# A change to a kernel

A Trainium2 kernel in raw Bass. Each change is traced through the code before it is run; then its result is given, and at the end why.

## The inputs

From the reference program:

~~~python
D_MODEL = 1024
BATCH = 1
SEQ = 1024
DEPTH = 1
DEC_BATCH = 8
DEC_SEQ = 4
PAST_LEN = 2048
PAGE_SIZE = 128
EXPAND = 2
D_MIX = EXPAND * D_MODEL
D_ATTN = D_MIX // 2
D_CONV = D_MIX - D_ATTN
HEAD_DIM = 64
N_HEADS = D_ATTN // HEAD_DIM
N_KV = 2
HPG = N_HEADS // N_KV
D_KV = N_KV * HEAD_DIM
BLK = 64
N_SEL = 16
WINDOW = 512
CMP_HID = 2 * HEAD_DIM
CONV_W = 3
N_BUCKETS = 32
MAX_DIST = 128
Q_BLOCK = 128
EPS = 1e-6
NEG = -1e30
PROJ_SIZES = (D_ATTN, D_KV, D_KV, D_KV, D_KV, D_KV, D_KV, 3 * N_HEADS, D_CONV, D_CONV, D_CONV, D_MIX)
D_IN = sum(PROJ_SIZES)
kernel_name = "hymba_nsa_shortconv_adaln_step"
_drawn_inputs = setup_inputs
def setup_inputs(seed: int = 0) -> dict:
    key = jax.random.key(seed)
    ks = jax.random.split(key, 32)
    n_pages = PAST_LEN // PAGE_SIZE
    n_used = DEC_BATCH * n_pages
    n_pool = n_used + n_used // 4
    win_buf = min(WINDOW, PAST_LEN)
    def nrm(k, shape, s=1.0):
        return s * jax.random.normal(k, shape, jnp.float32)
    page_table = jax.random.permutation(ks[0], n_pool)[:n_used].reshape(DEC_BATCH, n_pages).astype(jnp.int32)
    kv_page = (DEPTH, n_pool, PAGE_SIZE, N_KV, HEAD_DIM)
    kv_win = (DEPTH, DEC_BATCH, win_buf, N_KV, HEAD_DIM)
    return {
        "x_prompt": nrm(ks[1], (BATCH, SEQ, D_MODEL)),
        "x_sample": nrm(ks[2], (DEC_BATCH, DEC_SEQ, D_MODEL)),
        "cache_k_cmp": nrm(ks[3], kv_page),
        "cache_v_cmp": nrm(ks[4], kv_page),
        "cache_k_slc": nrm(ks[5], kv_page),
        "cache_v_slc": nrm(ks[6], kv_page),
        "cache_k_win": nrm(ks[7], kv_win),
        "cache_v_win": nrm(ks[8], kv_win),
        "state_conv": nrm(ks[9], (DEPTH, DEC_BATCH, CONV_W - 1, D_CONV)),
        "page_table": page_table,
        "c_prompt": nrm(ks[10], (BATCH, D_MODEL)),
        "c_sample": nrm(ks[11], (DEC_BATCH, D_MODEL)),
        "ada_w": nrm(ks[12], (DEPTH, D_MODEL, 3 * D_MODEL), 0.5 * D_MODEL ** -0.5),
        "ada_b": nrm(ks[13], (DEPTH, 3 * D_MODEL), 0.02),
        "norm_g": 1.0 + nrm(ks[14], (DEPTH, D_MODEL), 0.02),
        "w_in": nrm(ks[15], (DEPTH, D_MODEL, D_IN), D_MODEL ** -0.5),
        "cmp_pe_k": nrm(ks[16], (DEPTH, BLK, HEAD_DIM), 0.1),
        "cmp_w1_k": nrm(ks[17], (DEPTH, BLK * HEAD_DIM, CMP_HID), (BLK * HEAD_DIM) ** -0.5),
        "cmp_w2_k": nrm(ks[18], (DEPTH, CMP_HID, HEAD_DIM), CMP_HID ** -0.5),
        "cmp_pe_v": nrm(ks[19], (DEPTH, BLK, HEAD_DIM), 0.1),
        "cmp_w1_v": nrm(ks[20], (DEPTH, BLK * HEAD_DIM, CMP_HID), (BLK * HEAD_DIM) ** -0.5),
        "cmp_w2_v": nrm(ks[21], (DEPTH, CMP_HID, HEAD_DIM), CMP_HID ** -0.5),
        "conv_w": nrm(ks[22], (DEPTH, CONV_W, D_CONV), 0.5),
        "w_out": nrm(ks[23], (DEPTH, D_MIX, D_MODEL), D_MIX ** -0.5),
        "rel_bias": nrm(ks[24], (N_BUCKETS, N_HEADS), 0.5),
        "final_g": 1.0 + nrm(ks[25], (D_MODEL,), 0.02),
    }
def setup_inputs(seed=0):
    import zlib
    import numpy as np
    out = dict(_drawn_inputs(seed))
    spreads = {}
    factors = {'cache_k_cmp': 4.714,
     'cache_v_cmp': 3.38,
     'cache_k_slc': 7.066,
     'cache_v_slc': 6.008,
     'cmp_pe_k': 8.0,
     'cmp_pe_v': 8.0,
     'rel_bias': 3.376,
     'final_g': 2.803}
    for name, (base, spread) in spreads.items():
        noise = np.random.default_rng([zlib.crc32(name.encode()), seed]).standard_normal(out[name].shape)
        drawn = base * np.exp(spread * noise) if base else spread * noise
        out[name] = __import__('jax').numpy.asarray(drawn.astype(out[name].dtype))
    for name, factor in factors.items():
        out[name] = (out[name] * factor).astype(out[name].dtype)
    return out
~~~

## The kernel

This version passes the check below. Parts that the changes do not touch are left out, as marked.

~~~python
from contextlib import ExitStack
import concourse.bass as bass
from concourse import mybir
ALU = mybir.AluOpType
ACT = mybir.ActivationFunctionType
AX = mybir.AxisListType
F32 = mybir.dt.float32
F32R = mybir.dt.float32r
I32 = mybir.dt.int32
P = 128
D = 1024
S = 1024
# ... lines 13 to 18 left out
PAST, PAGE, WIN, BLK = 2048, 128, 512, 64
NH, NG, HD = 16, 2, 64
# ... lines 21 to 23 left out
NPB = S // BLK
# ... lines 25 to 36 left out
CB = 2 * P + NPB + 1
# ... lines 38 to 40 left out
def build(nc: "bass.Bass", x_prompt, x_sample, cache_k_cmp, cache_v_cmp, cache_k_slc, cache_v_slc, cache_k_win,
# ... lines 42 to 51 left out
    def sem(name):
        return ctx.enter_context(nc.semaphore(name))
# ... lines 54 to 59 left out
    with ctx:
        PS = ctx.enter_context(nc.psum_tensor("PS", [P, 8, 512], F32))
# ... lines 62 to 80 left out
        kcp = sb("kcp", [P, NG, 2 * NPB], F32R)
# ... lines 82 to 155 left out
        ksh, ksl = (sb(n, [P, NG, NPB + S], F32R, c4) for n in ("ksh", "ksl"))
# ... lines 157 to 167 left out
        cs = [sb(f"cs{i}", [P, 4, NPB], cx=c4) for i in range(2)]
# ... lines 169 to 177 left out
        near = sb("near", [P, NH, 2 * P], cx=c4)
        xq[0] = near[:, :, :].rearrange("p (a b) c -> p a (b c)", a=2)
        fac = sb("fac", [P, 2, 2, P], cx=c4)
        sb("apart", [P, 24], cx=c4)
        before = sb("before", [P, NSB, NSB], cx=c4)[0:64, :, :]
# ... lines 183 to 212 left out
        kwb.append(sb("kwb2", [P, NWIN, DKV], cx=c5))
        knt = sb("knt", [P, 2, SAMP], cx=c5)
        wtab = sb("wtab", [P, NWIN, P], cx=c5)
        bmask = sb("bmask", [P, 4, P], cx=c5)
        sb("apart5", [P, 3 * S + 64], cx=c5)
        kt5 = [sb(f"kt5{i}", [P, NSEL + NWIN, P], cx=c5) for i in range(2)]
        vb = [sb(f"vb{i}", [P, NSEL, DKV], cx=c5) for i in range(4)]
        vwb = [sb(f"vwb{i}", [P, NWIN, DKV], cx=c5) for i in range(4)]
        pt5 = sb("pt5", [P, NSEL + NWIN + 3, P], cx=c5)
        gt, eq = (pt5[0:64, 8 * i:8 * i + 8, :].rearrange("p a (b c) -> p (a b) c", c=NSB) for i in range(2))
        kb = [kb0, kb1, sb("kb2", [P, NSEL, DKV], cx=c5)]
        cm = sb("cm", [P, 4, NSB], cx=c5)
        pn = sb("pn", [P, 4, NSB], cx=c5)
        o5 = sb("o5", [P, P], cx=c5)
        imp = sb("imp", [P, NSB], cx=c5)
        rank = sb("rank", [P, NSB], cx=c5)
        out64 = sb("out64", [P, NSB], cx=c5)
        n5 = sb("n5", [P, 2, 4], cx=c5)
        r5 = sb("r5", [P, 2, 2], cx=c5)
        rc5 = sb("rc5", [P, 2, 4], cx=c5)
        i5 = sb("i5", [P, 2], cx=c5)
        sb("apart6", [P, 64], cx=c5)
        s5.append(sb("s51", [P, SEL + WN], cx=c5))
        c5.close()
        c6 = ExitStack()
        weights(7, c6)
        yo = sb("yo", [P, D], cx=c6)
        sb("apart7", [P, 1152], cx=c6)
        mr = sb("mr", [P, 16, P], cx=c6)
        mh = sb("mh", [P, 16, P], F32R, c6)
        ml = sb("ml", [P, 16, P], F32R, c6)
        for j in (10, 11, 12, 13, 14, 15):
            weights(j, c6)
        gbc = sb("gbc", [P, D], cx=c6)
        fgb = sb("fgb", [P, D], cx=c6)
        gate4, final4, x4 = (sb(n, [P, 256], cx=c6) for n in ("gate4", "final4", "x4"))
        fold = sb("fold", [P, P], cx=c6)
        sb("apart13", [P, 64], cx=c6)
        weights(8, c6)
        sb("apart9", [P, 576], cx=c6)
        xf = [sb(f"xf{i}", [P, D], cx=c6) for i in range(2)]
        s6 = sb("s6", [P, 4], cx=c6)
        yf = sb("yf", [P, D], cx=c6)
        sb("apart10", [P, 712], cx=c6)
        weights(9, c6)
        c6.close()
        const_ld, c_ld, row_st, rel_ld = sem("const_ld"), sem("c_ld"), sem("row_st"), sem("rel_ld")
        adaw_ld = [sem(f"adaw_ld{i}") for i in range(4)]
        ct_pe, ct_dve, ada_mm, ada_ev, ada_t, ada_col = (sem(n) for n in
            ("ct_pe", "ct_dve", "ada_mm", "ada_ev", "ada_t", "ada_col"))
        x_ld = [sem(f"x_ld{i}") for i in range(2)]
        x_ms, x_act, x_n, x_t, h_ev, h_hi, h_lo = (sem(n) for n in ("x_ms", "x_act", "x_n", "x_t", "h_ev", "h_hi", "h_lo"))
        wk_ld, wk_hi, wk_lo, kv_mm, kv_ev = (sem(n) for n in ("wk_ld", "wk_hi", "wk_lo", "kv_mm", "kv_ev"))
        dch, pch = sem("dch"), sem("pch")
        wr_ld = [sem(f"wr_ld{i}") for i in range(2)]
        w_hi, w_lo, p2_mm = sem("w_hi"), sem("w_lo"), sem("p2_mm")
        p2_ev = [sem(f"p2_ev{i}") for i in range(2)]
        q_hi, y_rdy, tail_rdy, tail_t, tail_ev = (sem(n) for n in
            ("q_hi", "y_rdy", "tail_rdy", "tail_t", "tail_ev"))
        ych_st, zab_st, q_st = sem("ych_st"), sem("zab_st"), sem("q_st")
        tb_mm, tb_ev, tb_rel = sem("tb_mm"), sem("tb_ev"), sem("tb_rel")
        out_st, xz = sem("out_st"), sem("xz")
        nout = [0]
        idx_ld, idx_a, idx_b, kc_st = sem("idx_ld"), sem("idx_a"), sem("idx_b"), sem("kc_st")
        xq_ld = [sem(f"xq_ld{i}") for i in range(4)]
        xp_ld = [sem(f"xp_ld{i}") for i in range(4)]
        w2_ld, x3_t, x3_mm, pe_rdy, hs_rdy, c3_mm, c3_hi, c3_ev = (sem(n) for n in
            ("w2_ld", "x3_t", "x3_mm", "pe_rdy", "hs_rdy", "c3_mm", "c3_hi", "c3_ev"))
        xe = [sem(f"xe{i}") for i in range(2)]
        c4_ld, kt_t, kt_hi, kt_lo, nr_rdy, sg_rdy, pad0 = (sem(n) for n in
            ("c4_ld", "kt_t", "kt_hi", "kt_lo", "nr_rdy", "sg_rdy", "pad0"))
        s_mm, m_rdy, mc_rdy, e_done, ec_done, r_rdy, sel_ev, mix_rdy, f_rdy, c_pool, c_rd, t_mm, pt_act, pv_mm, r_ev = (sem(n) for n in
            ("s_mm", "m_rdy", "mc_rdy", "e_done", "ec_done", "r_rdy", "sel_ev", "mix_rdy", "f_rdy", "c_pool", "c_rd", "t_mm", "pt_act", "pv_mm", "r_ev"))
        q_ld = [sem(f"q_ld{i}") for i in range(4)]
        za_ld = [sem(f"za_ld{i}") for i in range(2)]
        mix_st = [sem(f"mix_st{i}") for i in range(2)]
        c5_ld, g_st, gr_ld = sem("c5_ld"), sem("g_st"), sem("gr_ld")
        kg_ld = [sem(f"kg_ld{i}") for i in range(3)]
        vg_ld = [sem(f"vg_ld{i}") for i in range(4)]
        kw_ld = [sem(f"kw_ld{i}") for i in range(3)]
        vw_ld = [sem(f"vw_ld{i}") for i in range(4)]
        q5_rdy, nbn_rdy, t5, ev5, ev5d, pick_mm, pick_rdy, e5c, s5_mm, s5_ev, m5, e5, b5_rd, o5_mm, o5_cp, ot_t, mix5_rdy, mix5_st, kn_t, kn_ev = (
            sem(n) for n in ("q5_rdy nbn_rdy t5 ev5 ev5d pick_mm pick_rdy e5c s5_mm s5_ev m5 e5 b5_rd o5_mm o5_cp ot_t mix5_rdy mix5_st kn_t kn_ev".split()))
        wo_ld = list(zip(xp_ld + q_ld, [384, 384, 64, 64] + [128] * 4))
        mr_ld = [sem(f"mr_ld{i}") for i in range(2)]
        xf_ld = [sem(f"xf_ld{i}") for i in range(2)]
        c6_ld, wo_hi, wo_lo, m_hi, m_lo, y_mm, y_ev, y_sum, y_act, y_ms, y_out, y_st, yl_st = (
            sem(n) for n in "c6_ld wo_hi wo_lo m_hi m_lo y_mm y_ev y_sum y_act y_ms y_out y_st yl_st".split())
        wo_used, wo_whole, NJ = pick_mm, pick_rdy, 12
        def early(pq):
            return (range(0), range(0, 3), range(3, 5), range(5, 16))[pq]
        def wo_landed(j):
            x, base = wo_ld[j % 8]
            return x, base + (32 if j < 8 else 32 + 16)
        NU = 32
        NI = 2 * NU
        def unit(u):
            return u // 8, TILE_ORDER[u % 8]
        def head_of(u, h):
            return 8 * (h // 2) + 2 * (u // 8) + h % 2
        def pairs(t):
            return t.rearrange("p (g j) -> p g j", g=NG)
        def tiles_of(w):
            i = unit(w // 2)[1]
            return i + 1 if w % 2 == 0 else min(i + 1, 5) + 1
        def keys_of(w):
            k = (tiles_of(w) - w % 2) * P
            return k, {5: [384, 256], 6: [256, 512], 7: [384, 512], 8: [512, 512]}.get(k // P, [k])
        def first_key(w):
            return 0 if w % 2 else NPB
        def joined(u):
            return unit(u)[1] % 4 != 3
        def score_start(w):
            k, parts = keys_of(w)
            if len(parts) > 1:
                return 512 - parts[0]
            return NPB if w % 2 == 0 and joined(w // 2) else 0
        score_bank, score_prior, at, held_by = [], [], 0, {}
        for n in range(4 * NI):
            two = keys_of(n // 4)[0] > (384 if n % 8 == 7 and not joined(n // 8) else 512)
            at = (at + at % 2) % 4 if two else at
            banks = (at, at + 1) if two else (at,)
            score_bank.append(at)
            score_prior.append(max(held_by.get(b, -1) for b in banks))
            held_by.update((b, n) for b in banks)
            at = (at + len(banks)) % 4
        def cmp_bank(n):
            return score_bank[n] + (keys_of(n // 4)[0] > 384)
        def score_cols(b0, w):
            k, lo = keys_of(w)[0], score_start(w)
            return PS[:, b0:b0 + 2, :].rearrange("p a b -> p (a b)")[:, lo:lo + k] if lo + k > 512 else PS[:, b0, lo:lo + k]
        tile0 = [0]
        for w in range(NI):
            tile0.append(tile0[-1] + tiles_of(w))
        def slots(w):
            n = tiles_of(w)
            cuts = [(n * q + 2) // 4 for q in range(5)]
            return [range(cuts[q], cuts[q + 1]) for q in range(4)]
        def factors_of(w):
            return w + 1 + w // 2
        ring0 = [0]
        for w in range(NI):
            ring0.append(ring0[-1] + tiles_of(w) + w % 2)
        def ring(w, t):
            return ring0[w] + w % 2 + t
        def turn_bank(c):
            return (4, 5, 7)[c % 3]
        def turned(c):
            return pt_act, c + 1
        keys_by_dve = [False] * 3 + [True, False] * 3 + [True]
        by_dve = [False] * 26 + keys_by_dve + [False] * 6 + keys_by_dve + [False] * 6 + [False, True] * 3
        pair, third = [6, 7], [6, 7, 4]
        group_bank = []
        for n, banks in ((10, third), (10, pair), (6, pair), (10, third), (6, pair), (10, third), (6, pair), (6, third)):
            group_bank += [banks[m % len(banks)] for m in range(n)]
        group_prior = [max([m for m in range(n) if group_bank[m] == group_bank[n]], default=-1) for n in range(64)]
        def keys_turned(b, win):
            return 10 * (b // 2) + 6 * max(0, b // 2 - 1) + 5 * (b % 2) + (5 if win else 4)
        def copied(n):
            return (ev5d if by_dve[n] else ev5), sum(x == by_dve[n] for x in by_dve[:n + 1])
        class Chain:
            def __init__(self, eng, s):
                self.eng, self.s, self.n = eng, s, 0
            def link(self, ins):
                self.n += 1
                ins.then_inc(self.s, 1)
                self.eng.wait_ge(self.s, self.n)
        w3 = w_in.rearrange("l (k p) c -> p (l k) c", p=P)
        ada3 = ada_w.rearrange("l (k p) c -> p (l k) c", p=P)
        xp = x_prompt.rearrange("b (t p) c -> p (b t) c", p=P)
        xs = x_sample.rearrange("b t c -> (b t) c")
        def wcol(j, kind):
            if kind == QQ:
                return [(64 * j, 64), (512 + 64 * j, 64)]
            if kind == ZA:
                return [(O_Z + 64 * j, 64), (O_Z + 512 + 64 * j, 64)]
            return [({CC: O_C, HC: O_H, BC: O_B, ZC: O_Z + D}[kind] + P * j, P)]
        def tile_at(s):
            return (s - 1) % NTT
        def tokens_at(s):
            return slice(S, TOK) if s == 0 else slice((s - 1) * P, s * P)
# ... lines 394 to 399 left out
        def _(sp):
# ... lines 401 to 430 left out
            def load_rows(c, r):
                rows_, pe_ = ((p_kc, cmp_pe_k), (p_vc, cmp_pe_v))[c]
                for g in range(NG):
                    for e in range(2):
                        sp.dma_start(xp4[c][32 * r:32 * r + NPB, :, g, 64 * e:64 * e + 64],
                                     flat(rows_, (2 * r + e) * DKV + HD * g, [(BLK * DKV, NPB), (8 * DKV, 8), (1, HD)])).then_inc(xp_ld[c], 16)
                    sp.dma_start(xp4[c][32 * r + NPB:32 * r + NPB + 1, :, g, :], flat(pe_, 2 * r * HD, [(0, 1), (8 * HD, 8), (1, P)])).then_inc(xp_ld[c], 16)
# ... lines 438 to 471 left out
            sp.dma_start(edge[:, 0:P], k_edge).then_inc(c4_ld, 16)
            sp.dma_start(anyc[:, :], k_any).then_inc(c4_ld, 16)
# ... lines 474 to 476 left out
            sp.dma_start(near[:, :, :], flat(rowd, P - 1, [(XW - 1, P), (P * XW, NH), (1, 2 * P)])).then_inc(c4_ld, 16)
# ... lines 478 to 612 left out
        def _(po):
            chain = Chain(po, pch)
            chain.link(po.memset(relx[32:33, :], NEG))
# ... lines 616 to 703 left out
            po.memset(vcp[:, :, :], 0.0).then_inc(pad0, 1)
            for r in range(3):
                ins = po.memset(prc[r][:, :, :], 0.0)
            ins.then_inc(pad0, 1)
            po.wait_ge(sg_rdy, 2)
# ... lines 709 to 714 left out
            def first(u):
                w, i = 2 * u + 1, unit(u)[1]
                r, n = w % 3, 2 * i + 2
                if u >= 3:
                    po.wait_ge(t_mm, ring0[w - 2])
                    po.memset(prc[r][:, :, 0:NPB], 0.0)
                po.wait_ge(c_rd, u + 1)
                po.tensor_tensor(cs[u % 2][:, :, 0:n], cs[u % 2][:, :, 0:n], ext(nm[:, r, 4:8], (0, n)), ALU.subtract).then_inc(mc_rdy, 1)
# ... lines 723 to 726 left out
            def widen(w):
                u = w // 2
                i, c0_, a = unit(u)[1], head_of(u, 0), 1 + w % 2
# ... lines 730 to 736 left out
            def gate_o(u):
                m = mixs[u % 2]
                po.wait_ge(r_ev, u + 1)
                po.tensor_tensor(m[:, :, :], m[:, :, :], ow[:, :, :], ALU.add).then_inc(pch, 1)
                chain.n += 1
                po.wait_ge(za_ld[u % 2], 16 * (u // 2 + 1))
                po.wait_ge(pch, chain.n)
# ... lines 744 to 770 left out
            chain.link(po.memset(wtab[:, :, :], 0.0))
            chain.link(po.tensor_tensor(wtab[:, :, 96:128], wtab[:, :, 96:128], nb[:, :].rearrange("p (c i) -> p i c", i=NWIN), ALU.subtract))
            po.tensor_tensor(wtab[:, :, 0], wtab[:, :, 0], wedge[:, :], ALU.add).then_inc(pad0, 1)
# ... lines 774 to 795 left out
        def _(pe):
# ... lines 797 to 898 left out
            def turn(c, t):
                q, n = t // 16, 64 * c + t
                if t % 16 == 0:
                    pe.wait_ge(xq_ld[q], 32 * (c + 1))
                if t == 0:
                    pe.wait_ge(xp_ld[c], 384)
                if n == 3:
                    pe.wait_ge(p2_ev[1], 24)
                if n >= 4:
                    pe.wait_ge(xe[t % 2], n // 2 - 1)
                col = slice(t % 16 * DKV, (t % 16 + 1) * DKV)
                if t % 8 == 0:
                    for g in range(NG):
                        pe.transpose(PS[:, 0, 2 * P + P * g:3 * P + P * g], xp4[c][:, t // 8, g, :], ident[:, :])
                pe.transpose(PS[:, t % 4, 0:P], xq[q][:, 0, col], ident[:, :])
                pe.transpose(PS[:, t % 4, P:2 * P], xq[q][:, 1, col], ident[:, :]).then_inc(x3_t, 1)
            def pair(c, m):
                for e in (0, 1):
                    pe.wait_ge(xe[e], 32 * c + m + 1)
                for g in range(NG):
                    ins = pe.matmul(PS[:, 4 + g, 0:CB], w1[c][:, m, :], xt[m // 4 % 2][:, m % 4, g, :], start=(m == 0), stop=(m == 31))
                ins.then_inc(x3_mm, 1)
            def turn_keys(f):
                if f >= 2:
                    pe.wait_ge(kt_lo, 4 * (f - 1))
                if f == 3:
                    pe.wait_ge(c3_ev, 2)
                    pe.wait_ge(c3_hi, 1)
                a, half = f // 2, f % 2
                col = (C_KS, C_KW)[a]
                for q in range(4):
                    ins = pe.transpose(PS[:, 6 + f % 2, q * P:(q + 1) * P], kvt[:, 4 * half + q, col:col + DKV], ident[:, :])
                ins.then_inc(kt_t, 1)
            turn(0, 0)
            turn(0, 1)
            pe.wait_ge(xp_ld[2], 64)
            for m in range(32):
                if m in (1, 9, 17):
                    turn_keys(m // 8)
                if m < 31:
                    turn(0, 2 * m + 2)
                    turn(0, 2 * m + 3)
                pair(0, m)
            turn(1, 0)
            turn(1, 1)
            pe.wait_ge(w2_ld, 64)
            pe.wait_ge(kt_lo, 12)
            pe.wait_ge(hs_rdy, 1)
            for g in range(NG):
                pe.matmul(PS[64 * g:64 * g + 64, 6, 0:2 * P], w2[0][:, 0:64], hs3[:, g, 0:2 * P], start=True, stop=True)
            for g in range(NG):
                ins = pe.matmul(PS[:, 7, NPB * g:NPB * g + NPB], w2[0][:, :], hs3[:, g, 2 * P:2 * P + NPB], start=True, stop=True)
            ins.then_inc(c3_mm, 1)
            pe.wait_ge(xp_ld[3], 64)
            for m in range(32):
                if m == 5:
                    turn_keys(3)
                if m < 31:
                    turn(1, 2 * m + 2)
                    turn(1, 2 * m + 3)
                pair(1, m)
            def scores(w, h):
                u, n, g = w // 2, 4 * w + h, h // 2
                i = unit(u)[1]
                if h == 0:
                    pe.wait_ge(q_ld[u % 4], 16 * (u // 4 + 1))
                if score_prior[n] >= 0:
                    pe.wait_ge(e_done, score_prior[n] + 1)
                b0 = score_bank[n]
                q = qb[u % 4][:, h, :]
                kh, kl = (ksh, ksl) if w % 2 == 0 else (kwh, kwl)
                k, parts = keys_of(w)
                a = (i + 1) * P - k
                for c, m in enumerate(parts):
                    x, y = 0 if c else score_start(w), a + first_key(w)
                    end = x + m
                    if w % 2 == 0 and c == 0 and joined(u):
                        x, y = x - NPB, y - NPB
                    pe.matmul(PS[:, b0 + c, x:end], q, kh[:, g, y:y + end - x], start=True, stop=False)
                    ins = pe.matmul(PS[:, b0 + c, x:end], q, kl[:, g, y:y + end - x], start=False, stop=True)
                    a += m
                if w % 2 and h == 3 and not joined(u):
                    for hh in range(4):
                        c0_ = 384 + 2 * NPB * hh
                        ins = pe.matmul(PS[:, cmp_bank(n), c0_:c0_ + 2 * NPB], qb[u % 4][:, hh, :], kcp[:, hh // 2, :], start=True, stop=True)
                ins.then_inc(s_mm, 1)
            def turn_p(w, t):
                c = ring(w, t)
                if t == 0:
                    pe.wait_ge(e_done, 4 * w + 4)
                if w % 2 and t == tiles_of(w) - 1:
                    pe.wait_ge(c_pool, w // 2 + 1)
                if c >= 3:
                    pe.wait_ge(*turned(c - 3))
                if w % 2 and t == tiles_of(w) - 1:
                    pe.transpose(PS[:, turn_bank(c), 0:P], prc[w % 3][:, :, :].rearrange("p h n -> p (h n)"), ident[:, :]).then_inc(t_mm, 1)
                    return
                for h in range(4):
                    ins = pe.transpose(PS[:, turn_bank(c), h * P:(h + 1) * P], pr[w % 3][:, h, t * P:(t + 1) * P], ident[:, :])
                ins.then_inc(t_mm, 1)
            def turn_factors(u):
                c = ring0[2 * u + 1]
                pe.wait_ge(f_rdy, 2 * u + 2)
                if c >= 3:
                    pe.wait_ge(*turned(c - 3))
                for a in range(2):
                    for j in range(2):
                        ins = pe.transpose(PS[:, turn_bank(c), P * (2 * a + j):P * (2 * a + j) + P], wide[:, a, j, :], ident[:, :])
                ins.then_inc(t_mm, 1)
            def values(w, t):
                tc, u = tile0[w] + t, w // 2
                i = unit(u)[1]
                pe.wait_ge(*turned(ring(w, t)))
                cmp_ = w % 2 == 1 and t == tiles_of(w) - 1
                if w % 2 == 0 and t == 0 and u:
                    pe.wait_ge(r_ev, u)
                if w % 2 and t == 0:
                    pe.wait_ge(sel_ev, u + 1)
                if cmp_:
                    for j in range(2):
                        for g in range(NG):
                            ins = pe.matmul(PS[64 * g:64 * g + 64, 6, P * j:P * j + P], vcp[:, 2 * g + j, :], pt[tc % NPT5][:, 0, :], start=True, stop=True)
                    ins.then_inc(pv_mm, 1)
                    return
                a = 2 * P * (w % 2)
                for g in range(NG):
                    if w % 2:
                        v = kvt[:, max(0, i - 4) + t, C_VW + HD * g:C_VW + HD * g + HD]
                    else:
                        v = kvt[:, t, C_VS + HD * g:C_VS + HD * g + HD]
                    ins = pe.matmul(PS[64 * g:64 * g + 64, 6, a:a + 2 * P], v, pt[tc % NPT5][:, 2 * g:2 * g + 2, :].rearrange("p j c -> p (j c)"), start=(t == 0), stop=(t == tiles_of(w) - 1 - w % 2))
                ins.then_inc(pv_mm, 1)
            pe.wait_ge(kt_lo, 16)
            for h in range(4):
                scores(0, h)
            pe.wait_ge(hs_rdy, 2)
# ... lines 1035 to 1037 left out
            for h in range(4):
                ins = pe.matmul(PS[32 * h:32 * h + NPB, 4, 0:64], hs3[:, h // 2, 2 * P:2 * P + NPB], w2[1][:, 0:64], start=True, stop=True)
# ... lines 1040 to 1142 left out
            def pair_values(pq):
# ... lines 1144 to 1155 left out
                for n, both in enumerate(zip(value_ops(0), value_ops(1))):
# ... lines 1157 to 1160 left out
                    for b2, (x, a, v) in enumerate(both):
# ... lines 1162 to 1188 left out
            for tt in range(NTT - 1):
                n, b0 = rows_of(tt), 2 * (tt % 4)
                if tt >= 4:
                    pe.wait_ge(y_ev, tt - 3)
                for k in range(16):
# ... lines 1194 to 1199 left out
                    for a, b in ((mh, woh), (mh, wol), (ml, woh)):
                        for c in range(2):
                            ins = pe.matmul(PS[0:n, b0 + c, :], a[:, k, 0:n], b[k][:, 512 * c:512 * c + 512],
# ... lines 1203 to 1230 left out
        def _(act):
# ... lines 1232 to 1240 left out
            def kv_evac(s, c):
                m = 2 * s + c
                act.wait_ge(kv_mm, m + 1)
                cols = slice(c * KV0, c * KV0 + (KV0, KV1)[c])
                act.activation(kvt[:, s - 1, cols], PS[:, KVB[m % 4], 0:(KV0, KV1)[c]], ACT.Copy).then_inc(kv_ev, 1)
# ... lines 1246 to 1304 left out
            for j in range(8):
# ... lines 1306 to 1310 left out
                if j == 1:
                    act.activation(sg[:, 0:8, :], kvt[:, 0:8, C_G:C_G + 3 * NH], ACT.Sigmoid).then_inc(sg_rdy, 1)
                    act.activation(sg[0:SAMP, 8, :], kvs[0:SAMP, C_G:C_G + 3 * NH], ACT.Sigmoid).then_inc(sg_rdy, 1)
            def key_high(f, k):
                a, half, g, r = f // 2, f % 2, k // 2, k % 2
                act.wait_ge(kt_t, f + 1)
                act.activation((ksh, kwh)[a][64 * r:64 * r + 64, g, first_key(a) + 512 * half:first_key(a) + 512 * half + 512], PS[64 * g:64 * g + 64, 6 + f % 2, :], ACT.Copy).then_inc(kt_hi, 1)
# ... lines 1318 to 1325 left out
            for c in range(2):
                for m in range(32):
# ... lines 1328 to 1339 left out
                    if c == 0 and m == 28:
                        act.wait_ge(c4_ld, 32)
# ... lines 1342 to 1344 left out
                if c == 0:
                    act.wait_ge(c3_mm, 1)
                    act.activation(ksh[:, :, 0:NPB], PS[:, 7, 0:2 * NPB].rearrange("p (g n) -> p g n", g=NG), ACT.Copy)
                    act.activation(kcp[:, :, 0:NPB], PS[:, 7, 0:2 * NPB].rearrange("p (g n) -> p g n", g=NG), ACT.Copy).then_inc(c3_hi, 1)
            def exps(w, h):
                n, u = 4 * w + h, w // 2
                i = unit(u)[1]
                act.wait_ge(m_rdy, n + 1)
# ... lines 1353 to 1355 left out
                b0, r = score_bank[n], w % 3
                act.activation(pr[r][:, h, 0:k], score_cols(b0, w), ACT.Exp, scale=-1.0, bias=nm[:, r, h:h + 1], accum_out=rsum[:, r, h:h + 1]).then_inc(e_done, 1)
            def exp_first(u):
# ... lines 1359 to 1361 left out
                act.activation(prc[r][:, :, 0:2 * i + 2], cs[u % 2][:, :, 0:2 * i + 2], ACT.Exp, scale=-1.0).then_inc(ec_done, 1)
# ... lines 1363 to 1377 left out
            for w in range(2):
                for h in range(4):
                    exps(w, h)
                if w == 0:
                    act.wait_ge(c3_mm, 2)
                    act.wait_ge(pad0, 1)
                    for h in range(4):
                        own = slice(32 * h, 32 * h + NPB)
# ... lines 1386 to 1479 left out
        def _(dve):
            chain = Chain(dve, dch)
            link = chain.link
# ... lines 1483 to 1485 left out
            link(dve.tensor_scalar(scale1[:, :], vcol[:, :, 30], 1.0, None, ALU.add))
            dve.wait_ge(rel_ld, 64)
            dve.tensor_tensor(relx[0:32, :], relx[0:32, :], rel31[:, :], ALU.subtract).then_inc(tb_rel, 1)
            def normed(tt):
# ... lines 1490 to 1492 left out
                dve.tensor_scalar(ms[0:n, one], ssq[0:n, one], 1.0 / D, EPS, ALU.mult, ALU.add).then_inc(x_ms, 1)
# ... lines 1494 to 1507 left out
            both = PS[:, 0, 0:144].rearrange("p (k c) -> p k c", c=9)
            link(dve.tensor_tensor(scA[:, :, :], both[:, 8:16, :], ext(scale1[:, :], (0, 9)), ALU.add))
            link(dve.tensor_tensor(scA[:, :, :], scA[:, :, :], ext(vcol[:, :, 9], (0, 9)), ALU.mult))
            dve.tensor_tensor(scB[:, :, :], both[:, 0:8, :], ext(vcol[:, :, 29], (0, 9)), ALU.add).then_inc(ada_col, 1)
            dve.wait_ge(ada_col, 1)
            for tt in range(NTT):
                if tt == 8:
# ... lines 1515 to 1518 left out
                    dve.scalar_tensor_tensor(idxc[:, :], pgc[:, :], 2, ext(bass.AP(pidx[:, 0:1].tensor, pidx[:, 0:1].offset, [list(pidx[:, 0:1].ap[0])]), (0, 2)), ALU.mult, ALU.add).then_inc(idx_b, 1)
                    dve.wait_ge(idx_b, 1)
                    for q in range(4):
                        ins = dve.tensor_scalar(idxq[:, :, q], idxc[:, :], 4, q, ALU.mult, ALU.add)
                    ins.then_inc(idx_b, 1)
                    dve.scalar_tensor_tensor(idxs[:, :], pgs[:, :], 8, ext(bass.AP(pidx[:, 1:2].tensor, pidx[:, 1:2].offset, [list(pidx[:, 1:2].ap[0])]), (0, NB)), ALU.mult, ALU.add).then_inc(idx_b, 1)
# ... lines 1525 to 1528 left out
                if tt == 0:
# ... lines 1530 to 1532 left out
                    dve.tensor_tensor(out, out, ext(scB[:, :, 1:9], (0, TS)), ALU.add).then_inc(h_ev, 1)
                else:
                    for k in range(KC):
                        src = PS[:, bank + k // 4, P * (k % 4):P * (k % 4) + P]
                        ins = dve.tensor_scalar(h32[:, k, :], src, scA[:, k, 0:1], scB[:, k, 0:1], ALU.mult, ALU.add)
                        if k < KC - 1:
                            ins.then_inc(dch, 1)
                            chain.n += 1
                    dve.wait_ge(dch, chain.n)
# ... lines 1542 to 1557 left out
            def ev(j, kind):
# ... lines 1559 to 1561 left out
                if kind == HC:
# ... lines 1563 to 1576 left out
                    for r in (1, 0):
                        link(dve.scalar_tensor_tensor(yy[:, 0:S], uu[:, r:r + S], vcol[:, j, 10 + r:11 + r], yy[:, 0:S], ALU.mult, ALU.add))
                        link(dve.scalar_tensor_tensor(ys, us[:, :, r:r + TS], vcol[:, j, 10 + r:11 + r], ys, ALU.mult, ALU.add))
# ... lines 1580 to 1600 left out
            for j in range(8):
# ... lines 1602 to 1604 left out
                        split(jn, kn, j == 0 and kind == 0)
                    ev(j, kind)
                    if j == 2 and kind == 3:
                        dve.wait_ge(g_st, 16)
                        dve.memset(xp4[0][:, :, :, :], 0.0).then_inc(xz, 1)
                if j == 1:
                    dve.wait_ge(ada_mm, 2 * KC)
                    dve.wait_ge(c_ld, 48)
                    for c in range(4):
                        at = slice(256 * c, 256 * c + 256)
                        dve.tensor_tensor(gate[:, at], PS[32 * c:32 * c + 9, 7, 0:256], gate[:, at], ALU.add).then_inc(ada_ev, 1)
            def key_low(f, k):
                a, half, g, r = f // 2, f % 2, k // 2, k % 2
                rr, cols = slice(64 * r, 64 * r + 64), slice(first_key(a) + 512 * half, first_key(a) + 512 * half + 512)
                kh, kl = ((ksh, ksl), (kwh, kwl))[a]
                dve.wait_ge(kt_hi, 4 * f + 4)
                dve.tensor_tensor(kl[rr, g, cols], PS[64 * g:64 * g + 64, 6 + f % 2, :], f32(kh[rr, g, cols]), ALU.subtract).then_inc(kt_lo, 1)
            for c in range(2):
                for m in range(32):
                    n = 32 * c + m
                    dve.wait_ge(x3_t, 2 * n + 1)
                    if n == 4:
                        dve.wait_ge(q_st, 16 * 32)
                        dve.wait_ge(out_st, nout[0])
                    if n >= 8:
                        dve.wait_ge(x3_mm, n - 7)
                    if m % 4 == 0:
                        if n >= 8:
                            dve.wait_ge(x3_mm, n - 4)
                        dve.tensor_copy(xt[m // 4 % 2][:, :, :, 2 * P:CB].rearrange("p r g b -> p g r b"),
                                        PS[:, 0, 2 * P:4 * P].rearrange("p (g r b) -> p g r b", g=NG, b=32)[:, :, :, 0:NPB + 1])
                    for g in range(NG):
                        ins = dve.tensor_copy(xt[m // 4 % 2][0:64, m % 4, g, 0:2 * P], PS[64 * g:64 * g + 64, (2 * m) % 4, 0:2 * P])
                    ins.then_inc(xe[0], 1)
                    if c == 0 and m % 2 and m >= 11:
                        if m < 31:
                            key_low((m - 11) // 8, (m - 11) // 2 % 4)
                        else:
                            key_low(2, 2)
                            key_low(2, 3)
                    if c == 1 and m % 2 and 15 <= m < 23:
                        key_low(3, (m - 15) // 2)
                    if c == 1 and m == 24:
                        link(dve.memset(qbd[:, :, :], 0.0))
                        for g in range(NG):
                            half = slice(64 * g, 64 * g + 64)
                            ins = dve.tensor_copy(qbd[half, :, 32 * g:32 * g + 32].rearrange("p b (j t) -> p b j t", t=TS),
                                                  qs[half, :, :].rearrange("p j (b t) -> p b j t", t=TS))
                        ins.then_inc(q5_rdy, 1)
                dve.wait_ge(x3_mm, 32 * (c + 1))
                dve.tensor_copy(pebias[:, c:c + 1], PS[:, 4, CB - 1:CB]).then_inc(pe_rdy, 1)
                if c == 0:
                    dve.wait_ge(c3_mm, 1)
                    dve.wait_ge(c3_hi, 1)
                    dve.tensor_copy(kcs[:, :], PS[:, 6, 0:2 * P]).then_inc(c3_ev, 1)
                    dve.tensor_tensor(ksl[:, :, 0:NPB], PS[:, 7, 0:2 * NPB].rearrange("p (g n) -> p g n", g=NG), f32(kcp[:, :, 0:NPB]), ALU.subtract)
                    dve.tensor_tensor(kcp[:, :, NPB:2 * NPB], PS[:, 7, 0:2 * NPB].rearrange("p (g n) -> p g n", g=NG), f32(kcp[:, :, 0:NPB]), ALU.subtract).then_inc(c3_ev, 1)
            dve.wait_ge(c4_ld, 48)
            link(dve.memset(edge[:, P:3 * P], 0.0))
            link(dve.tensor_scalar(edge[:, 0:P], edge[:, 0:P], -1.0, None, ALU.mult))
            dve.wait_ge(pad0, 2)
            dve.wait_ge(sg_rdy, 2)
            def maxima(w, h):
                n, u = 4 * w + h, w // 2
                i = unit(u)[1]
                dve.wait_ge(s_mm, n + 1)
# ... lines 1671 to 1676 stand in the diff
                    dve.tensor_reduce(cs[u % 2][:, :, :], PS[:, cmp_bank(n), 384:512].rearrange("p (h a n) -> p h n a", h=4, a=2), AX.X, ALU.add).then_inc(dch, 1)
                    chain.n += 1
                cols, low = score_cols(b0, w), nm[:, r, h:h + 1]
                far = max(0, k - 2 * P)
# ... lines 1681 to 1697 stand in the diff
                    dve.wait_ge(dch, chain.n)
                    m0, head = max(0, 2 * i - 2), head_of(u, 0)
                    cb = 2 * i + 2 - m0
                    row = tcmp[:, 2 * i - m0 + 1, head:head + 1]
                    tab = bass.AP(row.tensor, row.offset, [list(row.ap[0]), [8, NG], [1, 2], [-NH, cb]])
                    late = cs[u % 2][:, :, m0:m0 + cb].rearrange("p (g j) n -> p g j n", g=NG)
                    link(dve.tensor_tensor(late, late, tab, ALU.subtract))
                    dve.tensor_reduce(nm[:, r, 4:8], cs[u % 2][:, :, 0:2 * i + 2], AX.X, ALU.min).then_inc(c_rd, 1)
            def factors(w):
                dve.wait_ge(e_done, 4 * w + 4)
                if w >= 3:
                    dve.wait_ge(f_rdy, w - 2)
                r = w % 3
                dve.reciprocal(rrec[:, r, 0:4], rsum[:, r, 0:4]).then_inc(r_rdy, 1)
            def first_factors(u):
                i, c0_, r = unit(u)[1], head_of(u, 0), (2 * u + 1) % 3
                dve.wait_ge(ec_done, u + 1)
                if u >= 3:
                    dve.wait_ge(c_pool, u - 2)
                link(dve.tensor_reduce(rsum[:, r, 4:8], prc[r][:, :, 0:2 * i + 2], AX.X, ALU.add))
                link(dve.reciprocal(rrec[:, r, 4:8], rsum[:, r, 4:8]))
                if i == 0:
                    link(dve.tensor_scalar(rrec[:, r, 4:8], rrec[:, r, 4:8], anyc[:, :], None, ALU.mult))
                dve.tensor_tensor(pairs(rg[:, r, 4:8]), pairs(rrec[:, r, 4:8]),
                                  sg[:, i, 0:NH].rearrange("p (g j) -> p g j", g=NG)[:, :, c0_:c0_ + 2], ALU.mult).then_inc(r_rdy, 1)
            def selected_o(u):
                dve.wait_ge(pv_mm, tile0[2 * u + 1])
                dve.wait_ge(*turned(ring0[2 * u + 1]))
                if u >= 2:
                    dve.wait_ge(mix_st[u % 2], 16 * (u // 2))
                dve.tensor_tensor(mixs[u % 2][:, :, :], PS[:, 6, 0:2 * P].rearrange("p (j c) -> p j c", j=2), fac[:, 0, :, :], ALU.mult).then_inc(sel_ev, 1)
            def near_o(u):
                dve.wait_ge(pv_mm, tile0[2 * u + 2])
                if u:
                    dve.wait_ge(mix_rdy, u)
                link(dve.tensor_tensor(ow[:, :, :], PS[:, 6, 2 * P:4 * P].rearrange("p (j c) -> p j c", j=2), fac[:, 1, :, :], ALU.mult))
                dve.wait_ge(sel_ev, u + 1)
                dve.tensor_tensor(mixs[u % 2][:, :, :], PS[:, 6, 0:2 * P].rearrange("p (j c) -> p j c", j=2), mixs[u % 2][:, :, :], ALU.add).then_inc(r_ev, 1)
            for w in range(2):
                for h in range(4):
                    maxima(w, h)
                if w == 0:
                    factors(0)
                    dve.wait_ge(c3_mm, 2)
                    dve.wait_ge(c3_hi, 2)
                    for q in range(2):
                        dve.tensor_copy(vcs[:, 4 * q:4 * q + 4, :], PS[0:NSB, 6 + q, :].rearrange("p (b c) -> p b c", c=DKV)).then_inc(c3_ev, 1)
            for w in range(NI):
                for h, part in enumerate(slots(w)):
                    if h == 1 and w % 2 == 0 and w:
                        near_o(w // 2 - 1)
                    if w + 2 < NI:
                        maxima(w + 2, h)
                    if w + 1 < NI and h == 0:
                        factors(w + 1)
                    if w % 2 == 0 and h == 1:
                        first_factors(w // 2)
                    if w % 2 and h == 1:
                        selected_o(w // 2)
            near_o(NU - 1)
            dve.wait_ge(pv_mm, tile0[NI])
            dve.wait_ge(c5_ld, 16 * 11)
            dve.wait_ge(gr_ld, 16 * 32)
            def wo_low(j):
                dve.wait_ge(wo_hi, j + 1)
                dve.tensor_tensor(wol[j][:, :], wor[j][:, :], f32(woh[j][:, :]), ALU.subtract).then_inc(wo_lo, 1)
            def choose():
                dve.wait_ge(pick_mm, 1)
# ... lines 1766 to 1769 left out
                link(dve.tensor_reduce(rc5[:, 0, :], cm[:, :, :], AX.X, ALU.max))
                dve.tensor_tensor(cm[:, :, :], cm[:, :, :], ext(rc5[:, 0, :], (0, NSB)), ALU.subtract).then_inc(pick_rdy, 1)
                dve.wait_ge(e5c, 1)
                link(dve.tensor_reduce(rc5[:, 0, :], cm[:, :, :], AX.X, ALU.add))
# ... lines 1774 to 1786 left out
                link(dve.tensor_tensor(gt, gt, eq, ALU.add))
                link(dve.tensor_reduce(rank[0:64, :], gt, AX.X, ALU.add))
# ... lines 1789 to 1791 left out
                dve.wait_ge(pad0, 3)
            def pair_rows(pq):
# ... lines 1794 to 1797 left out
                link(dve.tensor_tensor_reduce(s[:, PAST:SEL], PS[:, 5, 0:SAMP], nbnew[:, pq, :], 1.0, -3.0e38, ALU.subtract, ALU.max, top(0)))
                link(dve.tensor_tensor_reduce(s[:, SEL + WIN:SEL + WN], PS[:, 5, SAMP:2 * SAMP], nbnew[:, pq, :], 1.0, -3.0e38, ALU.subtract, ALU.max, top(1)))
# ... lines 1800 to 1802 left out
                link(dve.tensor_tensor_reduce(s[:, 0:PAST].rearrange("p (i c) -> p i c", i=NSEL),
                                              PS[:, 0:4, :].rearrange("p k (i c) -> p (k i) c", c=P),
                                              bass.AP(m.tensor, m.offset, [list(m.ap[0]), [0, NSEL], [1, P]]), 1.0,
                                              top(0), ALU.add, ALU.max, top(0)))
                link(dve.tensor_tensor_reduce(s[:, SEL:SEL + WIN], PS[:, 4, :], wtab[:, :, :].rearrange("p i c -> p (i c)"), 1.0,
                                              top(1), ALU.add, ALU.max, top(1)))
                dve.sem_inc(s5_ev, 1)
                dve.tensor_scalar(n5[:, r, 2:4], n5[:, r, 0:2], -1.0, None, ALU.mult).then_inc(m5, 1)
            def combine(pq):
# ... lines 1812 to 1816 left out
                link(dve.scalar_tensor_tensor(o5[:, :], PS[:, 5, 2 * P:3 * P], i5[:, 1:2], o5[:, :], ALU.mult, ALU.add))
                dve.scalar_tensor_tensor(o5[:, :], PS[:, 5, 3 * P:4 * P], gr[:, pq, 0:1], o5[:, :], ALU.mult, ALU.add).then_inc(o5_cp, 1)
# ... lines 1819 to 1876 left out
            for tt in range(NTT - 1):
                b0 = 2 * (tt % 4)
                if tt == NTT - 2:
                    for k in range(NJ):
# ... lines 1881 to 1884 left out
                        dve.tensor_tensor(wos[k][:, :], f32(woh[k][:, :]), f32(wol[k][:, :]), ALU.add).then_inc(wo_whole, 1)
# ... lines 1886 to 1891 left out
                dve.tensor_tensor(yf[:, :], PS[:, b0:b0 + 2, :].rearrange("p a b -> p (a b)"), gbc[:, :], ALU.mult).then_inc(y_ev, 1)
                dve.wait_ge(y_ev, tt + 1)
                dve.wait_ge(xf_ld[tt % 2], 16 * (tt // 2 + 1))
                dve.tensor_tensor(yf[:, :], yf[:, :], xf[tt % 2][:, :], ALU.add).then_inc(y_sum, 1)
                dve.wait_ge(y_act, 2 * tt + 1)
                dve.tensor_scalar(s6[:, 1:2], s6[:, 0:1], 1.0 / D, EPS, ALU.mult, ALU.add).then_inc(y_ms, 1)
# ... lines 1898 to 1903 left out
            dve.tensor_tensor(yf[:, 0:256], yf[:, 0:256], x4[:, :], ALU.add).then_inc(y_sum, 1)
            dve.wait_ge(y_mm, 2 * NTT + 1)
            dve.tensor_scalar(s6[:, 1:2], PS[:, 2, 0:1], 1.0 / D, EPS, ALU.mult, ALU.add).then_inc(y_ms, 1)
# ... lines 1907 to 1963 left out
~~~

## The check

Each version is built for the chip and then run in the instruction-level simulator with its race detector on. The run must end, and the outputs must be finite and agree with the reference within bounds. A version can fail by a data race, a semaphore race, a deadlock, NaN or inf, wrong values, a read of memory that it has not written, or a refusal by the build. The simulator fills memory that was never written with NaN and refuses most reads of bytes that still belong to an earlier tile.

## Change 1, to the kernel above

~~~diff
--- before.py
+++ after.py
@@ -1671,6 +1671,12 @@
                 k, parts = keys_of(w)
                 b0, r = score_bank[n], w % 3
                 both = w % 2 and h == 3
+                if w % 2 == 0 and joined(u):
+                    if h == 0 and u >= 2:
+                        dve.wait_ge(ec_done, u - 1)
+                    x = score_start(w)
+                    dve.tensor_copy(cs[u % 2][:, h, :], PS[:, b0, x - NPB:x]).then_inc(dch, 1)
+                    chain.n += 1
                 if both and not joined(u):
                     if u >= 2:
                         dve.wait_ge(ec_done, u - 1)
@@ -1681,17 +1687,7 @@
                 if far and w % 2 and i >= 4:
                     link(dve.tensor_tensor_reduce(cols[:, 0:far], cols[:, 0:far], edge[:, :], 1.0, 3.0e38, ALU.add, ALU.min, low))
                 elif far:
-                    chain.n += 1
-                    dve.tensor_reduce(low, cols[:, 0:far], AX.X, ALU.min).then_inc(dch, 1)
-                found = chain.n
-                if w % 2 == 0 and joined(u):
-                    if h == 0 and u >= 2:
-                        dve.wait_ge(ec_done, u - 1)
-                    x = score_start(w)
-                    dve.tensor_copy(cs[u % 2][:, h, :], PS[:, b0, x - NPB:x]).then_inc(dch, 1)
-                    chain.n += 1
-                if far:
-                    dve.wait_ge(dch, found)
+                    link(dve.tensor_reduce(low, cols[:, 0:far], AX.X, ALU.min))
                 dve.tensor_tensor_reduce(cols[:, far:k], cols[:, far:k], near[:, head_of(u, h), 2 * P - (k - far):2 * P], 1.0,
                                          low if far else 3.0e38, ALU.add, ALU.min, low).then_inc(m_rdy, 1)
                 if both:
~~~

### Trace

1. Hunks.
   - Hunk 1 adds, ahead of the `both and not joined(u)` block, a block for even `w` with `joined(u)`: a wait on `ec_done`, a `tensor_copy` from PSUM bank `b0` to `cs[u % 2][:, h, :]`, an increment of `dch` and `chain.n += 1`.
   - Hunk 2 turns the far-part `tensor_reduce` into a `link`. It removes `found`, the same copy block from its later place, and `if far: dve.wait_ge(dch, found)`.
   - No buffer, shape or semaphore is new; one DVE instruction moves ahead of another.

2. Are the names in the moved block bound where it now stands? It uses `w`, `u`, `h`, `b0`, `dve` and `chain`. `n, u = 4 * w + h, w // 2` and `b0, r = score_bank[n], w % 3` both come before it. It binds `x` itself, and no later printed line of `maxima` needs another `x`. It uses neither `cols` nor `low`, which are bound later.

3. Are the columns in bounds and written? `joined(u)` excludes i = 3 and i = 7.
   - i = 0: k = 128, one part, `score_start` = 16, so the copy reads columns 0:16.
   - i = 4: k = 640, parts [384, 256], start 128, so it reads 112:128.
   - i = 6: k = 896, parts [384, 512], since `7: [384, 512]`; again 112:128.
   - i = 5: k = 768, parts [256, 512], start 256, so it reads 240:256.

   In `scores`, `x, y = x - NPB, y - NPB` extends the first matmul over exactly those 16 columns. The wait `dve.wait_ge(s_mm, n + 1)` still precedes the copy, and both matmuls of that head precede the increment. The operands are one PSUM source and an SBUF destination, which VectorE allows.

4. Does the chain count agree with the increments?
   - Far case, joined, even `w`, starting from `chain.n` = N: the copy increments `dch` and the count becomes N+1. The `link` makes it N+2, attaches its increment to the reduce, and waits for N+2. Only both increments together reach that value.
   - i = 0 or 1: far = 0, so there is one copy, the count is N+1 and there is no wait. The following `tensor_tensor_reduce` takes 3.0e38, so it needs no result of the chain.
   - Odd `w`, far, i < 4: the reduce is linked and waited for. If h = 3 and not joined, the `cs` reduce before it adds one, and the link's total includes it.
   - Odd `w`, i >= 4: the edge branch was already a `link`; the removed second wait only repeated it.

   The counts close in every branch.

5. Is `low` still safe as a scalar? The Trainium skill's VectorE page warns that a `[P,1]` statistic fed to the next op without a semaphore is read stale, DRAIN or not. The removed `wait_ge(dch, found)` was that guard. `link` ends with `self.eng.wait_ge(self.s, self.n)`, so the guard is now inside it. Where far = 0, `low` is only the output.

6. Can the earlier `ec_done` wait close a cycle? At h = 0, u = 2, it asks for `ec_done` 1, that is `exp_first(0)`; at u = 31 it asks for 30. It previously stood after the far reduce, whose only printed product is a `dch` count and `low`; the `m_rdy` of that head came after the wait in both versions. Thus no increment of `m_rdy`, `c_rd` or `r_rdy` that came before the wait now comes after it. The printed waits on `dch` are all on DVE.

7. Is `cs` still protected against overwriting? Slot u % 2 is last read by `exp_first(u - 2)`, which signals `ec_done` u-1. The copy at h = 0 comes after that wait, and h = 1 to 3 follow on the same queue. For u = 0 and 1 neither version waits. Readers: at h = 3 of odd `w`, `dve.wait_ge(dch, chain.n)` covers all four copies before the `late` link. Pool waits on `c_rd`, issued after that.

8. Can ACT or PE reach bank `b0` while the copy still reads? ACT waits on `m_rdy` n+1, attached to the `tensor_tensor_reduce`, after the copy in VectorE's strict FIFO; where far > 0 the link also waits for the copy itself. PE reuses the bank only after `e_done`, behind that exponential. The copy's 16 columns lie below `cols`, so the in-place write does not alter them. The copy and the reduce share an engine and touch disjoint outputs, so swapping them adds no conflict.

9. Weighing: the values computed are identical, the order changes only between two independent VectorE instructions, and the far wait becomes stronger. The riskiest access is the scalar read of `low` after its guard was removed, closed by the wait inside `link`. Forecast: the version passes.

Verdict before the run: it passes the check (chance of passing: 97 in 100).

### Result

The version passed the check.

## Why change 1 passed

A near version failed with a data race:

~~~text
PsumBankConflict: PSUM bank conflict (core 0): Activation READ(PS) and the earlier DVE READ(PS) both use PSUM bank 0, partitions 0-31, and nothing orders them: the earlier instruction is DVE instruction #477 and engine Activation is only synchronized with DVE instructions through #476.
Prior Instruction I-15581 : DVE TensorCopy out=[dt.float32@cs0_set:[[64, 128], [1, 16]]] in=[dt.float32@PS_set:[[4096, 128], [1, 16]]]  update:S[cs_rd]++1
[cut]
~~~

From that version to this one (the hunks that bear on the fault; 2 others are left out):

~~~diff
--- before.py
+++ after.py
@@ -967,6 +965,4 @@
                 if score_prior[n] >= 0:
                     pe.wait_ge(e_done, score_prior[n] + 1)
-                    if score_prior[n] % 8 < 4 and joined(score_prior[n] // 8):
-                        pe.wait_ge(cs_rd, copied_scores(score_prior[n]))
                 b0 = score_bank[n]
                 q = qb[u % 4][:, h, :]
@@ -1676,4 +1672,10 @@
                 b0, r = score_bank[n], w % 3
                 both = w % 2 and h == 3
+                if w % 2 == 0 and joined(u):
+                    if h == 0 and u >= 2:
+                        dve.wait_ge(ec_done, u - 1)
+                    x = score_start(w)
+                    dve.tensor_copy(cs[u % 2][:, h, :], PS[:, b0, x - NPB:x]).then_inc(dch, 1)
+                    chain.n += 1
                 if both and not joined(u):
                     if u >= 2:
@@ -1689,11 +1691,4 @@
                 dve.tensor_tensor_reduce(cols[:, far:k], cols[:, far:k], near[:, head_of(u, h), 2 * P - (k - far):2 * P], 1.0,
                                          low if far else 3.0e38, ALU.add, ALU.min, low).then_inc(m_rdy, 1)
-                if w % 2 == 0 and joined(u):
-                    if h == 0 and u >= 2:
-                        dve.wait_ge(ec_done, u - 1)
-                    x = score_start(w)
-                    dve.tensor_copy(cs[u % 2][:, h, :], PS[:, b0, x - NPB:x]).then_inc(cs_rd, 1)
-                if both and joined(u):
-                    dve.wait_ge(cs_rd, copied_scores(n))
                 if both:
                     dve.wait_ge(dch, chain.n)
~~~

The easiest place to break is the end of the copy's read of the score bank. `exps` reads the same bank after `act.wait_ge(m_rdy, n + 1)`, and `m_rdy` is incremented by the `tensor_tensor_reduce` that follows the copy. Moving the copy up, ahead of the far `tensor_reduce`, keeps it in front of that increment, so ScalarE's wait covers it.

The near version issued the copy after the `m_rdy` instruction and signalled `cs_rd`. Its message shows the result: Activation was synchronized through DVE #476, while the copy to `cs0`, with `S[cs_rd]++1`, was #477. The cut second instruction is likely the `exps` read of bank 0. There `pe.wait_ge(cs_rd, copied_scores(score_prior[n]))` guarded only PE's reuse of the bank; nothing printed guarded ScalarE.

Two reads conflict: this comes from the message, and the Trainium skill's PSUM page also counts ScalarE-read with VectorE-read on one bank and quadrant as a collision. Chip behaviour of either version is not run.

The removed `dve.wait_ge(dch, found)` is replaced by the wait inside `link`, which still stands between the far reduce and the scalar read of `low`.

The trace in hindsight. The forecast was right. Step 8 decided it: ACT waits for `m_rdy`, attached after the copy. Step 9 ranked the scalar `low` as riskier, but step 5 closes that too.

One step has a false count. Step 3 says "both matmuls of that head precede the increment"; for i = 4, 5 and 6 there are two parts and so four matmuls, of which the first two write the copied columns. All four precede `s_mm`, so its conclusion stands.

Steps 6 and 7 rest partly on left-out lines of `exp_first`. The pass settles, for the simulator, the early `ec_done` wait and the far = 0 case, where no `dch` wait stands between copy and reduce.

To carry over. When a PSUM read is moved among instructions of one engine, check that it stays ahead of the increment that releases the bank to every other engine, readers included, and that a removed wait on a per-partition scalar is replaced before its use.
